# A change to a kernel

A Trainium2 kernel in raw Bass. Each change is traced through the code before it is run; then its result is given, and at the end why.

## The inputs

From the reference program:

~~~python
D_MODEL = 1024
BATCH = 1
SEQ = 256
DEPTH = 1
GLA_HEADS = 4
GLA_DK = D_MODEL // 8
GLA_DV = D_MODEL // 4
GLA_LOWRANK = 16
GLA_GATE_NORM = 16.0
GLA_CHUNK = 64
MOBA_HEADS = 8
MOBA_HD = D_MODEL // 8
MOBA_BLOCK = 256
MOBA_TOPK = 3
MOBA_Q_CHUNK = 16
ROPE_THETA = 500000.0
ROPE_DIM = MOBA_HD // 4
PEER_HEADS = 8
PEER_NKEYS = 128
PEER_N_EXPERTS = PEER_NKEYS * PEER_NKEYS
PEER_DKEY = 256
PEER_TOPK = 16
PEER_TOKEN_CHUNK = 128
DEEPNORM_ALPHA = (2.0 * DEPTH) ** 0.25
DEEPNORM_BETA = (8.0 * DEPTH) ** -0.25
LN_EPS = 1e-5
RMS_EPS = 1e-6
NEG_INF = -1e30
GLA_QK_W = GLA_HEADS * GLA_DK
GLA_V_W = GLA_HEADS * GLA_DV
MOBA_W = MOBA_HEADS * MOBA_HD
IN_SPLITS = (GLA_QK_W, GLA_QK_W, GLA_V_W, GLA_V_W, GLA_LOWRANK, MOBA_W, MOBA_W, MOBA_W, D_MODEL, D_MODEL)
IN_IS_VALUE = (False, False, True, False, False, False, False, True, False, False)
IN_WIDTH = sum(IN_SPLITS)
IN_SPLIT_POINTS = tuple(int(v) for v in np.cumsum(IN_SPLITS)[:-1])
def setup_inputs(seed: int = 0) -> dict:
    key = jax.random.key(seed)
    ks = jax.random.split(key, 16)
    f32 = jnp.float32
    def nrm(k, shape, s):
        return jax.random.normal(k, shape, f32) * s
    col_scale = jnp.concatenate([jnp.full((w,), DEEPNORM_BETA if is_v else 1.0, f32)
                                 for w, is_v in zip(IN_SPLITS, IN_IS_VALUE)])
    return {
        "x": nrm(ks[0], (BATCH, SEQ, D_MODEL), 1.0),
        "w_in": nrm(ks[1], (DEPTH, D_MODEL, IN_WIDTH), D_MODEL ** -0.5) * col_scale,
        "gla_w_decay": nrm(ks[2], (DEPTH, GLA_LOWRANK, GLA_QK_W), GLA_LOWRANK ** -0.5),
        "gla_b_decay": nrm(ks[3], (DEPTH, GLA_QK_W), 0.1),
        "gla_norm_g": 1.0 + nrm(ks[4], (DEPTH, GLA_DV), 0.02),
        "w_out": nrm(ks[5], (DEPTH, D_MODEL, D_MODEL), D_MODEL ** -0.5 * DEEPNORM_BETA),
        "ln1_g": 1.0 + nrm(ks[6], (DEPTH, D_MODEL), 0.02),
        "ln1_b": nrm(ks[7], (DEPTH, D_MODEL), 0.02),
        "peer_w_q": nrm(ks[8], (DEPTH, D_MODEL, PEER_HEADS * PEER_DKEY), D_MODEL ** -0.5),
        "peer_sub_keys": nrm(ks[9], (DEPTH, 2, PEER_NKEYS, PEER_DKEY // 2), (PEER_DKEY // 2) ** -0.5),
        "peer_u": nrm(ks[10], (DEPTH, PEER_N_EXPERTS, D_MODEL), D_MODEL ** -0.5),
        "peer_v": nrm(ks[11], (DEPTH, PEER_N_EXPERTS, D_MODEL), DEEPNORM_BETA),
        "ln2_g": 1.0 + nrm(ks[12], (DEPTH, D_MODEL), 0.02),
        "ln2_b": nrm(ks[13], (DEPTH, D_MODEL), 0.02),
    }
def setup_inputs(seed=0):
    import zlib
    import numpy as np
    out = dict(_drawn_inputs(seed))
    spreads = {}
    factors = {'gla_norm_g': 3.701, 'ln2_g': 2.89, 'ln2_b': 2.747}
    for name, (base, spread) in spreads.items():
        noise = np.random.default_rng([zlib.crc32(name.encode()), seed]).standard_normal(out[name].shape)
        drawn = base * np.exp(spread * noise) if base else spread * noise
        out[name] = __import__('jax').numpy.asarray(drawn.astype(out[name].dtype))
    for name, factor in factors.items():
        out[name] = (out[name] * factor).astype(out[name].dtype)
    return out
~~~

## The kernel

This version passes the check below. Parts that the changes do not touch are left out, as marked.

~~~python
import numpy as np
import concourse.bass as bass
from concourse import mybir
from concourse.alu_op_type import AluOpType as ALU
F32 = mybir.dt.float32
F32R = mybir.dt.float32r
BF16 = mybir.dt.bfloat16
U32 = mybir.dt.uint32
ACT = mybir.ActivationFunctionType
AX = mybir.AxisListType
P = 128
SEQ, D = 256, 1024
NT = SEQ // P
# ... lines 14 to 23 left out
PH, NK, TOPK = 8, 128, 16
PAIR_ROWS = ((0, 1, 16), (1, 3, 8), (3, 16, 4))
PAIRS = sum((end - first) * width for first, end, width in PAIR_ROWS)
# ... lines 27 to 43 left out
TILES_OUT = D // P
TILES_Q = PH * 2
TILES_U = NK
TILES_V = NK
T_OUT = TILES_IN
T_Q = T_OUT + TILES_OUT
T_U = T_Q + TILES_Q
T_V = T_U + TILES_U
# ... lines 52 to 58 left out
GLA_DS, GLA_STATE, GLA_OUT, GLA_SSQ, GLA_VAR = (53, 54, 55), (54, 55, 56), (56, 57), (57, 58), (58, 59)
GLA_SQRT, GLA_RMS = (59, 60), (60, 61)
GATE_B, TIMES_GATE_B, GATE_A = 56, (57, 58), 60
TAIL = 3
# ... lines 63 to 69 stand in the diff
LN2_BANKS = (2, 4)
LN2_LOADS, LN2_COPIES = 16, 14
QW = D // 4
NTMP = 2
CHUNKS = SEQ // BLK
SLOW_CHUNKS = 28
ONE_PER_TWO, ONE_PER_TILE = 32, 88
SEL_AT = (27, 87)
EXP_AT = (24, 83)
def after(c):
    if c < SLOW_CHUNKS:
        return ONE_PER_TWO + 2 * c + 1
    return ONE_PER_TILE + c - SLOW_CHUNKS
CHUNK_AFTER = {after(c): c for c in range(CHUNKS)}
FIRST_LATE = after(0) + 1
H_DONE = after(CHUNKS - 1) + 2
def late_tokens(u):
    return BLK * sum(after(c) < u for c in range(CHUNKS))
# ... lines 88 to 91 left out
class Tile:
    def __init__(self, first, i=None, per=0):
        self.first, self.i, self.per = first, i, per
        self.slot = first % NS
    def plus(self, n):
        return Tile(self.first + n, self.i, self.per)
    def number(self, add=0):
        return self.first + add if self.i is None else self.i * self.per + (self.first + add)
    def round(self, times=1, add=0):
        r = self.first // NS * times + add
        return r if self.i is None else self.i * (self.per // NS * times) + r
class Chain:
# ... lines 104 to 112 left out
    def step(self, ins):
        ins.then_inc(self.sem, 1)
        self.n += 1
    def wait(self):
        if self.i is None:
            self.eng.wait_ge(self.sem, self.n)
        else:
            hold(self.eng, self.sem, self.i * self.per + self.n, self.spare)
    def do(self, ins):
        self.step(ins)
        self.wait()
def head_at(step, m):
    h, odd = divmod(m - HEADS - HEAD_STEPS[step], 2)
# ... lines 126 to 129 left out
def layer(nc, x, xT, w_lr, w_tiles_in, w_tiles_out, w_tiles_q, w_tiles_u, w_tiles_v, w_decay,
          b_decay, norm_g, keysT, ln1_g, ln1_b, ln2_g, ln2_b, cos, sin, out):
    start = (nc.sbuf_base + 63) // 64 * 64
    at = [start]
    def place(name, shape, dt=F32, alias=None):
        size = int(np.prod(shape[1:])) * (2 if dt is BF16 else 4)
        offset = at[0] if alias is None else alias
        t = nc.alloc_sbuf_tensor_at(name, shape, dt, offset=offset)
        if alias is None:
            at[0] += (size + 31) // 32 * 32
        return t
    ring_at = at[0]
    raw = place("raw", [P, NS, W])
    wlo = place("wlo", [P, NS, W], F32R, alias=ring_at)
    whi = place("whi", [P, NS, W], F32R)
    act_at = at[0]
    ahi = place("ahi", [P, KC, SEQ], F32R)
# ... lines 147 to 152 stand in the diff
    mv = place("mv", [P, NT, 2])
    rstd = place("rstd", [P, NT])
    shift = place("shift", [P, 1])
    gate_warm = place("gate_warm", [P, 1])
    at[0] = (at[0] + 63) // 64 * 64
    work_at = at[0]
    proj = place("proj", [P, NT, PW])
    xraw_at = at[0]
    xraw = place("xraw", [P, KC, SEQ])
    rope_t = place("rope_t", [P, 4, 2 * MH, HALF])
    state = place("state", [P, NCH - 1, GH, GDV], alias=xraw_at)
# ... lines 164 to 172 left out
    zeros_at = at[0]
    attT = place("attT", [P, NT, GH, P])
    zeros = place("zeros", [P, CW + P], F32R, alias=zeros_at)
# ... lines 176 to 181 left out
    lrT = place("lrT", [GLR, SEQ])
# ... lines 183 to 191 left out
    assert at[0] <= nc.sbuf_usable_end, at[0]
    at[0] = work_at
    H = place("H", [P, NK, SEQ])
    row = SEQ * 4
    topi = place("topi", [P, 2, 2, P], U32, alias=work_at + 96 * row)
    pos = place("pos", [P, 2, P], U32, alias=work_at + 98 * row)
    posab = place("posab", [P, 2, 2, P], U32, alias=work_at + 104 * row)
    posf = place("posf", [P, 2, 2 * P], BF16, alias=work_at + 106 * row)
    topf = place("topf", [P, 2, 2 * P], BF16, alias=work_at + 107 * row)
    sel = place("sel", [P, 3, 2, P], alias=work_at + 108 * row)
# ... lines 202 to 228 stand in the diff
    names = ("raw_full0 raw_full1 raw_full2 raw_full3 raw_first zeros_ready hi_first lo_first in_xT0 in_xT1 in_xT2 in_xT3 in_lr in_x in_small "
             "in_ln1 in_ln2 hi_ready lo_ready lo_first_q tiles_used evac_act evac_dve consts "
             "act_split_hi act_split_lo lr_done lr_copied z_done z_read roped mo_tp mo_qk mo_s mo_max "
# ... lines 232 to 239 stand in the diff
    in_xT = [S[f"in_xT{n}"] for n in range(NS)]
    block = nc.Block()
    block.__enter__()
# ... lines 243 to 245 left out
    def _(sp):
        def load(tile, src, wait=True):
            if wait:
                sp.wait_ge(S["tiles_used"], tile.number(1 - NS))
            sp.dma_start(raw[:, tile.slot, :], src).then_inc(raw_full[tile.slot], 16)
        sp.dma_start(raw[:, 0, 0:CW], w_tiles_in[0, :, 0:CW]).then_inc(S["raw_first"], 16)
        sp.dma_start(raw[:, 0, CW:], w_tiles_in[0, :, CW:]).then_inc(raw_full[0], 16)
        for k in range(1, NS):
            load(Tile(k), w_tiles_in[k, :, :], wait=False)
        sp.dma_start(wlr[:, :, :], w_lr).then_inc(S["in_lr"], 16)
        for dst, src in ((wdec[:, :], w_decay), (bdec[:, :], b_decay), (rope_c[:, :, :], cos),
                         (rope_s[:, :, :], sin), (keys[:, :, :], keysT),
                         (gnorm[:, :], norm_g.to_broadcast([P, GDV]))):
            sp.dma_start(dst, src).then_inc(S["in_small"], 16)
        for first, n, src, skip in ((0, TILES_IN, w_tiles_in, 1), (T_OUT, TILES_OUT, w_tiles_out, 0),
                                    (T_Q, TILES_Q, w_tiles_q, 0), (T_U, TILES_U, w_tiles_u, 0),
# ... lines 262 to 265 left out
        for half in range(2):
            cols = slice(half * CW, (half + 1) * CW)
            sp.wait_ge(S["out_ready"], half + 1)
            sp.dma_start(out[P:2 * P, cols], xt[:, 1, cols]).then_inc(S["stored"], 16)
        sp.wait_ge(S["stored"], 32 * NT)
    @block.gpsimd
    def _(pool):
        own = Chain(pool, S["pool_own"], S["spare"])
        pool.memset(zeros[:, :].bitcast(F32), 0.0).then_inc(S["zeros_ready"], 1)
        pool.wait_ge(S["tiles_used"], 1)
# ... lines 276 to 283 left out
        own.step(pool.affine_select(out=ident[:, :], in_=ident[:, :], compare_op=ALU.not_equal, fill=1.0,
                                    base=0, pattern=[[-1, P]], channel_multiplier=1))
        for c in (0, 2):
            part = causal[:, c * P:(c + 1) * P]
            own.step(pool.affine_select(out=part, in_=part, compare_op=ALU.is_ge, fill=NEG, base=0,
                                        pattern=[[-1, P]], channel_multiplier=1))
        own.do(pool.affine_select(out=chunk_mask[:, :], in_=chunk_mask[:, :], compare_op=ALU.is_ge,
                                  fill=0.0, base=0, pattern=[[1, P]], channel_multiplier=-1))
        own.do(pool.memset(chunk_mask[0:GC, GC:P], 0.0))
        pool.sem_inc(S["consts"], 1)
        pool.wait_ge(S["tiles_used"], 4)
        pool.dma_start(xt[:, :, :], x.rearrange("(t p) d -> p t d", p=P)).then_inc(S["in_x"], 16)
        pool.dma_start(g1b[:, :], ln1_g.to_broadcast([P, D])).then_inc(S["in_ln1"], 16)
        pool.dma_start(b1b[:, :], ln1_b.to_broadcast([P, D])).then_inc(S["in_ln1"], 16)
        def rope():
            pool.wait_ge(S["in_small"], 96)
            for t in range(NT):
# ... lines 301 to 307 left out
                own.wait()
# ... lines 309 to 312 left out
        def ln_bias(b, done):
            for half in range(2):
                cols = slice(half * CW, (half + 1) * CW)
                pool.tensor_tensor(xt[:, 0, cols], xt[:, 0, cols], b[:, cols], ALU.add).then_inc(S[done], 1)
        for m in range(4 * LOOPED, T_Q - AHEAD):
            for t in range(NT):
                if m == TIMES_NORM[t]:
                    pool.wait_ge(S["gates_f"], 1)
                    r = proj[:, t, AT["r_a"]:AT["r_a"] + D].rearrange("p (h v) -> p h v", v=GDV)
                    pool.tensor_tensor(r, r, gnorm[:, None, :].to_broadcast([P, GH, GDV]), ALU.mult)\
                        .then_inc(S["gates_p"], 1)
                if m == TIMES_GATE_B[t]:
# ... lines 325 to 327 left out
                    pool.tensor_tensor(yb, yb, proj[:, t, AT["gate_b"]:AT["gate_b"] + D], ALU.mult)\
                        .then_inc(S["gates_p"], 1)
        def split_lo_q(tile):
            pool.wait_ge(S["hi_ready"], tile.number(1))
            pool.tensor_tensor(wlo[:, tile.slot, :], raw[:, tile.slot, :], whi[:, tile.slot, :].bitcast(F32),
                               ALU.subtract).then_inc(S["lo_first_q"], 1)
        split_lo_q(Tile(T_Q))
        pool.wait_ge(S["in_ln1"], 32)
        pool.wait_ge(S["ln_scaled"], 1)
        own.do(pool.tensor_tensor(xt[:, 0, :], xt[:, 0, :], g1b[:, :], ALU.mult))
        ln_bias(b1b, "ln_done0")
        split_lo_q(Tile(T_Q + 1))
# ... lines 340 to 354 stand in the diff
                pool.wait_ge(S["tiles_used"], T_V + LN2_LOADS + 4 * (4 * n + quarter))
                pool.dma_start(dst[:, cols], src[:, cols].to_broadcast([P, QW])).then_inc(S["in_ln2"], 16)
        pool.wait_ge(S["in_ln2"], 128)
        pool.wait_ge(S["ln_scaled"], 2)
        own.do(pool.tensor_tensor(xt[:, 0, :], xt[:, 0, :], g2b[:, :], ALU.mult))
        ln_bias(b2b, "out_ready0")
    @block.scalar
    def _(act):
        own = Chain(act, S["act_own"], S["spare"])
        def split_hi(tile):
            act.wait_ge(raw_full[tile.slot], tile.round(16, 16))
            act.activation(whi[:, tile.slot, :], raw[:, tile.slot, :], ACT.Copy)\
                .then_inc(S["hi_ready"], 1)
        def evac(c, bank, dst, reg):
            if reg:
                spare_hold(act, S["tiles_used"], c)
            else:
                act.wait_ge(S["tiles_used"], c)
            act.activation(dst, ps[:, bank, :], ACT.Copy).then_inc(S["evac_act"], 1)
        for k in range(NS):
            act.dma_start(xraw[:, 2 * k:2 * k + 2, :], xT[:, 2 * k:2 * k + 2, :]).then_inc(in_xT[k], 16)
        for k in range(NS):
            act.wait_ge(in_xT[k], 16)
            act.activation(ahi[:, 2 * k:2 * k + 2, :], xraw[:, 2 * k:2 * k + 2, :], ACT.Copy)\
                .then_inc(S["act_split_hi"], 1)
            if k == 0:
                for half, full in enumerate((S["raw_first"], raw_full[0])):
                    cols = slice(half * CW, (half + 1) * CW)
                    act.wait_ge(full, 16)
                    act.activation(whi[:, 0, cols], raw[:, 0, cols], ACT.Copy).then_inc(S["hi_first"], 1)
# ... lines 385 to 387 left out
        for k in range(8):
# ... lines 389 to 391 left out
            if k == 4:
                act.wait_ge(S["lr_done"], 1)
                act.activation(lrT[:, :], ps[0:GLR, 4, 0:SEQ], ACT.Copy).then_inc(S["lr_copied"], 1)
# ... lines 395 to 403 left out
        own.do(act.activation(l, l, ACT.Exp, scale=-1.0))
# ... lines 405 to 408 left out
        def y_high(b):
            act.wait_ge(S["y_tp"], b + 1)
            act.activation(ahi[:, 2 * b:2 * b + 2, :].rearrange("p k n -> p (k n)"), ps[:, Y_BANKS[b], :],
                           ACT.Copy).then_inc(S["act_split_hi"], 1)
        def gate_a_rest():
            act.wait_ge(S["tiles_used"], T_OUT)
# ... lines 415 to 417 left out
        for m in range(4 * LOOPED, T_OUT):
# ... lines 419 to 427 left out
            if h is not None:
                act.wait_ge(S["mo_tp"], h + 1)
                act.activation(qk[:, h % 2, :], ps[:, 4, :], ACT.Copy).then_inc(S["mo_qk"], 1)
# ... lines 431 to 459 left out
                act.wait_ge(S["tiles_used"], T_OUT - 4)
# ... lines 461 to 488 left out
        for k in range(TILES_OUT - AHEAD + 1):
# ... lines 490 to 494 left out
            if k in (TILES_OUT - AHEAD - 2, TILES_OUT - AHEAD - 1):
# ... lines 496 to 498 left out
                for half in range(2):
                    act.activation(ps[:, LN1_BANKS[n] + half, :], (g1b, b1b)[n][:, half * CW:(half + 1) * CW], ACT.Copy)\
                        .then_inc(S["g1_ready"], 1)
        layer_norm(0, 0)
        ln_sqrt(0, 1)
        split_hi(Tile(T_Q + 1))
        for n in range(2 * NT):
            j, t = divmod(n, NT)
            act.wait_ge(S["x1_tp"], n + 1)
            act.activation(ahi[:, 4 * j:4 * j + 4, t * P:(t + 1) * P],
                           ps[:, OUTB[2 * t + j], :].rearrange("p (k n) -> p k n", n=P), ACT.Copy)\
                .then_inc(S["act_split_hi"], 1)
        split_hi(Tile(T_Q + 2))
        with act.Fori(0, TILES_Q // 4) as i:
            for k in range(4):
# ... lines 514 to 526 stand in the diff
                if tile.first - T_V >= NS:
                    act.wait_ge(S["tiles_used"], tile.number(1 - NS))
            else:
                spare_hold(act, S["tiles_used"], tile.number(1 - NS))
            src = H[:, n, :] if tile.i is None else H[:, bass.ds(n, 1), :].rearrange("p a n -> p (a n)")
            act.activation(hhi[:, tile.slot, :], src, ACT.Copy).then_inc(S["w_hi"], 1)
        for u in range(TILES_U):
            if u == 96:
                act.wait_ge(S["sel_tp"], NT)
            late = late_tokens(u)
            act.wait_ge(S["tiles_used"], T_U + u + 1)
# ... lines 538 to 550 stand in the diff
                    act.wait_ge(S["r_neg"], t + 1)
                    act.activation(gdiff[:, 1, :], gdiff[:, 1, :], ACT.Exp).then_inc(S["r_exp"], 1)
            if u >= H_DONE:
                act.wait_ge(S["g_used"], CHUNKS)
                split_h(Tile(T_V + u - H_DONE))
        act.wait_ge(S["merged"], TILES_U - FIRST_LATE)
# ... lines 557 to 559 left out
        def value_tiles(first, end):
            with act.Fori(first, end) as i:
# ... lines 562 to 567 left out
        for n, b in enumerate((g2b, b2b)):
            for half in range(2):
                act.activation(ps[:, LN2_BANKS[n] + half, :], b[:, half * CW:(half + 1) * CW], ACT.Copy)\
                    .then_inc(S["g2_ready"], 1)
# ... lines 572 to 579 left out
        for half in range(2):
            cols = slice(half * CW, (half + 1) * CW)
            act.wait_ge(S["out_ready0"], half + 1)
            act.dma_start(out[0:P, cols], xt[:, 0, cols]).then_inc(S["stored"], 16)
    @block.vector
    def _(dve):
        own = Chain(dve, S["dve_own"], S["spare"])
# ... lines 587 to 602 left out
                dve.sem_inc(S["lo_ready"], 1)
# ... lines 604 to 608 left out
                dve.wait_ge(S["tiles_used"], k + 1)
# ... lines 610 to 617 left out
        own.wait()
# ... lines 619 to 624 left out
                    spare_hold(dve, S["tiles_used"], tile.number(1))
                    dve.tensor_copy(proj[:, 1, bass.ds((i * 2 + k // 4) * CW, CW)],
                                    ps[:, 2 * (k // 4) + 1, :]).then_inc(S["evac_dve"], 1)
        def decay_sums():
# ... lines 629 to 639 left out
            own.wait()
# ... lines 641 to 652 left out
        def normalize(h):
# ... lines 654 to 656 left out
            own.wait()
# ... lines 658 to 664 left out
        def y_low(b):
            dve.wait_ge(S["act_split_hi"], NS + b + 1)
            dve.tensor_tensor(alo[:, 2 * b:2 * b + 2, :].rearrange("p k n -> p (k n)"), ps[:, Y_BANKS[b], :],
                              ahi[:, 2 * b:2 * b + 2, :].rearrange("p k n -> p (k n)").bitcast(F32),
                              ALU.subtract).then_inc(S["act_split_lo"], 1)
        def y(b):
# ... lines 671 to 674 left out
            own.wait()
# ... lines 676 to 679 left out
        def times_norm(t, heads):
# ... lines 681 to 685 left out
            own.wait()
        for m in range(4 * LOOPED, T_OUT):
# ... lines 688 to 703 left out
            for b in range(2):
                if m == GLA_QK[b]:
                    dve.wait_ge(S["gl_exp"], 1)
                    dve.wait_ge(S["gl_tp"], 1)
                    def part(n):
# ... lines 709 to 726 left out
            for n in range(1, NCH - 1):
                if m == GLA_STATE[n]:
                    dve.wait_ge(S["gl_ds"], n + 1)
                    for h in range(GH):
                        bank = DS_BANKS[n][h // 2]
# ... lines 732 to 735 left out
                    own.wait()
# ... lines 737 to 762 left out
                dve.wait_ge(S["tiles_used"], m + 1)
# ... lines 764 to 774 left out
        def norm(n, banks, gain, bank_done, gain_ready, tiles, done):
# ... lines 776 to 780 left out
            def variance(t):
                own.wait()
# ... lines 783 to 787 left out
            dve.wait_ge(S["half_done"], n + 1)
# ... lines 789 to 792 left out
            dve.scalar_tensor_tensor(out=shift[:, :], in0=mv[:, 0, 0:1], scalar=-1.0, in1=rstd[:, 0:1],
                                     op0=ALU.mult, op1=ALU.mult).then_inc(S["ln_shift"], 1)
            dve.wait_ge(S[bank_done], 2)
            total(1, 0)
            dve.wait_ge(S["tiles_used"], tiles)
# ... lines 798 to 806 left out
            for half, cols in enumerate(halves):
                dve.scalar_tensor_tensor(out=xt[:, 1, cols], in0=xt[:, 1, cols], scalar=rstd[:, 1:2],
                                         in1=ps[:, gain[1] + half, :], op0=ALU.mult, op1=ALU.add)\
                    .then_inc(S[done], 1)
        def x1_low():
            dve.sem_inc(S["lo_ready"], 2)
            for n in range(2 * NT):
                j, t = divmod(n, NT)
                dve.wait_ge(S["act_split_hi"], NS + 4 + n + 1)
                part = (slice(None), slice(4 * j, 4 * j + 4), slice(t * P, (t + 1) * P))
                dve.tensor_tensor(alo[part], ps[:, OUTB[2 * t + j], :].rearrange("p (k n) -> p k n", n=P),
                                  ahi[part].bitcast(F32), ALU.subtract).then_inc(S["act_split_lo"], 1)
# ... lines 819 to 822 left out
        def routing(t):
# ... lines 824 to 826 left out
            for h in range(PH):
                ids = topi[:, h // 4, 1, h % 4 * 2 * TOPK:(h % 4 + 1) * 2 * TOPK].rearrange("p (a k) -> p a k", a=2)
                at = pos[:, 1, h * TOPK:(h + 1) * TOPK]
                dve.wait_ge(S["sc_copied"], 2 * h + 2)
# ... lines 831 to 833 left out
                own.wait()
# ... lines 835 to 837 left out
                own.wait()
                for a in range(2):
                    own.step(dve.match_replace(s[a], top[:, a, 0:8], s[a], LOWEST))
                own.wait()
# ... lines 842 to 844 left out
                own.wait()
                for a in range(2):
                    own.step(dve_idx(ids[:, a, 8:16], top[:, a, 8:16], s[a]))
                at_pair = 0
                for first, end, width in PAIR_ROWS:
                    rows = end - first
                    pairs = cand[:, at_pair:at_pair + rows * width].rearrange("p (a b) -> p a b", b=width)
                    own.step(dve.tensor_tensor(pairs, top[:, 0, first:end, None].to_broadcast([P, rows, width]),
                                               top[:, 1, None, 0:width].to_broadcast([P, rows, width]), ALU.add))
                    at_pair += rows * width
                own.wait()
                yield
                own.do(dve_max(vals[:, h, 0:8], flat))
                own.do(dve_idx(at[:, 0:8], vals[:, h, 0:8], flat))
# ... lines 859 to 861 left out
                own.do(dve_idx(at[:, 8:16], vals[:, h, 8:16], flat))
                yield
            which = pos[:, 1, :]
            own.step(dve.tensor_copy(topf[:, 1, :].rearrange("p (q n) -> p q n", q=2), topi[:, :, 1, :]))
            own.step(dve.tensor_scalar(posab[:, 0, 1, :], which, 2, None, ALU.logical_shift_right))
            own.do(dve.tensor_scalar(posab[:, 1, 1, :], which, P - 1, None, ALU.bitwise_and))
# ... lines 868 to 874 stand in the diff
            own.do(dve.scalar_tensor_tensor(out=past, in0=unit, scalar=8.0, in1=past, op0=ALU.is_ge, op1=ALU.add))
            own.step(dve.tensor_tensor(unit, past, over, ALU.add))
            own.do(dve.tensor_tensor(twice, past, past4, ALU.add))
            own.do(dve.scalar_tensor_tensor(out=twice, in0=twice, scalar=2.0, in1=over, op0=ALU.mult, op1=ALU.add))
            own.do(dve.scalar_tensor_tensor(out=place_in, in0=twice, scalar=-4.0, in1=place_in, op0=ALU.mult,
                                            op1=ALU.add))
            own.do(dve.tensor_tensor(gdiff[:, 1, :].rearrange("p (h k) -> p h k", k=TOPK), vals,
                                     vals[:, :, 0:1].to_broadcast([P, PH, TOPK]), ALU.subtract))
            dve.sem_inc(S["r_neg"], 1)
            yield
            dve.wait_ge(S["iotas_ready"], 2)
            for a in range(2):
# ... lines 887 to 899 stand in the diff
            e = gdiff[:, 1, :].rearrange("p (h k) -> p h k", k=TOPK)
            own.do(dve.tensor_reduce(gsum[:, :], e, AX.X, ALU.add))
            own.do(dve.reciprocal(gsum[:, :], gsum[:, :]))
            own.do(dve.tensor_tensor(sel[:, 2, 1, :].rearrange("p (h k) -> p h k", k=TOPK), e,
                                     gsum[:, :, None].to_broadcast([P, PH, TOPK]), ALU.mult))
            dve.sem_inc(S["sel_done"], 1)
# ... lines 906 to 930 stand in the diff
            dve.wait_ge(S["hid_used"], u + 1)
            dve.wait_ge(S["g_used"], late // BLK)
            dve.tensor_tensor(H[:, u, 0:late], H[:, u, 0:late], gelu_late[:, u % NTMP, 0:late], ALU.mult)\
                .then_inc(S["merged"], 1)
        steps = routing(0)
        for k in range(TILES_Q):
            split_lo(Tile(T_Q + k + AHEAD))
            dve.wait_ge(S["sc_done"], k + 1)
            dve.tensor_copy(sc[:, k, :, :], ps[:, k % 2, 0:2 * NK].rearrange("p (t k) -> p t k", t=NT))\
                .then_inc(S["sc_copied"], 1)
# ... lines 941 to 943 left out
        def split_h(tile):
            n = tile.number(-T_V)
            if tile.i is None:
                dve.wait_ge(S["w_hi"], n + 1)
                src = H[:, n, :]
            else:
                dve.wait_ge(S["w_hi"], tile.number(1 - T_V))
                src = H[:, bass.ds(n, 1), :].rearrange("p a n -> p (a n)")
            dve.tensor_tensor(hlo[:, tile.slot, :], src, hhi[:, tile.slot, :].bitcast(F32), ALU.subtract)\
                .then_inc(S["w_lo"], 1)
        for u in range(TILES_U):
            if u >= FIRST_LATE:
                merge(u)
            c = CHUNK_AFTER.get(u)
            if c is not None:
                into_h(c)
            for t in range(NT):
                if u == SEL_AT[t] + 1:
                    take_sel(t)
            c = CHUNK_AFTER.get(u + 2)
            if c is not None:
                hots(c)
            split_lo(Tile(T_U + u + AHEAD))
            if u in EXP_AT:
                assert next(steps, True)
            if u == EXP_AT[0] + 1:
                steps = routing(1)
            for _ in range(routing_steps(int(u > EXP_AT[0]), TILES_Q + u)):
                next(steps, None)
            for t in range(NT):
                if u == EXP_AT[t] + 1:
                    gates(t)
            if u >= H_DONE:
                split_h(Tile(T_V + u - H_DONE))
        for k in range(4):
            split_h(Tile(T_V + k + AHEAD))
            split_lo(Tile(T_V + k + AHEAD))
        with dve.Fori(1, TILES_V // 4 - 1) as i:
# ... lines 982 to 988 left out
        norm(1, VB, LN2_BANKS, "out_bank", "g2_ready", T_END, "out_ready")
    @block.tensor
    def _(pe):
        def tile_ready(tile):
            pe.wait_ge(S["lo_ready"], tile.number(1))
# ... lines 994 to 1006 left out
                last.then_inc(S["tiles_used"], 1)
# ... lines 1008 to 1017 left out
        last.then_inc(S["tiles_used"], 1)
# ... lines 1019 to 1039 left out
        def turn(dst, src):
            return pe.transpose(dst, src, ident[:, :])
# ... lines 1042 to 1109 left out
        def gla_output(t):
            pe.wait_ge(S["gl_state"], t + 2)
            for h in range(GH):
                v = AT["v_a"] + h * GDV
                bank = ((6, 7), (4, 5))[t][h // 2]
# ... lines 1115 to 1173 left out
            out_half(tile, k, 1).then_inc(S["tiles_used"], 1)
        pe.wait_ge(S["act_split_lo"], NS + 4)
        for k in range(TILES_OUT - TAIL, TILES_OUT):
            tile = Tile(T_OUT + k)
            tile_ready(tile)
            for half in range(2):
                last = out_half(tile, k, 0, (half,))
                if k == TILES_OUT - 1:
                    last.then_inc(S[("x1_bank", "half_done")[half]], 1)
        for half in range(2):
# ... lines 1184 to 1186 left out
                    last.then_inc(S["tiles_used"], 1)
            if half == 0:
                last.then_inc(S["x1_bank"], 1)
        pe.wait_ge(S["lo_first_q"], 1)
        pe.wait_ge(S["ln_var"], 1)
        for n in range(WARM_LN):
            pe.matmul(ps[:, OUTB[1], :], ahi[:, 0, 0:P], whi[:, Tile(T_Q).slot, 0:CW], start=True, stop=True)
        for j in range(2):
            for t in range(NT):
                pe.wait_ge(S[("ln_done0", "ln_done")[t]], j + 1)
# ... lines 1197 to 1209 stand in the diff
        def scores(k, i=None):
            if i is None:
                pe.wait_ge(S["q_copied"], k + 1)
                if k >= 2:
                    pe.wait_ge(S["sc_copied"], k - 1)
            else:
                pe.wait_ge(S["q_copied"], i * 4 + (k + 1))
                pe.wait_ge(S["sc_copied"], i * 4 + (k - 1))
            for t in range(NT):
# ... lines 1219 to 1232 stand in the diff
            for a in range(3):
# ... lines 1234 to 1268 stand in the diff
                gate_tables(k // 2, k // 2)
        hidden(ONE_PER_TWO + 4, SEL_AT[1] + 1, 2, 2)
        sel_transposes(1)
        hidden(ONE_PER_TILE, after(CHUNKS - 1) + 1, 4, SLOW_CHUNKS)
        hidden(after(CHUNKS - 1) + 1, TILES_U)
        def values(tile, t, start, stop, halves=(0, 1)):
            tok = slice(t * P, (t + 1) * P)
            for half in halves:
                cols = slice(half * CW, (half + 1) * CW)
                o = ps[:, VB[2 * t + half], :]
                hh, hl = hhi[:, tile.slot, tok], hlo[:, tile.slot, tok]
                wh, wl = whi[:, tile.slot, cols], wlo[:, tile.slot, cols]
                pe.matmul(o, hh, wh, start=start, stop=False)
                pe.matmul(o, hh, wl, start=False, stop=False)
                last = pe.matmul(o, hl, wh, start=False, stop=stop)
            return last
        def values_ready(tile):
            pe.wait_ge(S["w_lo"], tile.number(1 - T_V))
            tile_ready(tile)
        pe.wait_ge(S["g_used"], CHUNKS)
        pe.wait_ge(S["selT_done"], NT)
        for k in range(4):
            tile = Tile(T_V + k)
            values_ready(tile)
            values(tile, 0, k == 0, False)
            values(tile, 1, k == 0, False).then_inc(S["tiles_used"], 1)
        with pe.Fori(1, TILES_V // 4 - 1) as i:
# ... lines 1296 to 1299 left out
                values(tile, 1, False, False).then_inc(S["tiles_used"], 1)
# ... lines 1301 to 1303 left out
            values(Tile(m), 1, False, False).then_inc(S["tiles_used"], 1)
        for m in range(T_END - TAIL, T_END):
            values_ready(Tile(m))
            for half in range(2):
                last = values(Tile(m), 0, False, m == T_END - 1, (half,))
                if m == T_END - 1:
                    last.then_inc(S[("out_bank", "half_done")[half]], 1)
        for half in range(2):
# ... lines 1312 to 1314 left out
                    last.then_inc(S["tiles_used"], 1)
            if half == 0:
                last.then_inc(S["out_bank"], 1)
# ... lines 1318 to 1362 left out
~~~

## The check

Each version is built for the chip and then run in the instruction-level simulator with its race detector on. The run must end, and the outputs must be finite and agree with the reference within bounds. A version can fail by a data race, a semaphore race, a deadlock, NaN or inf, wrong values, a read of memory that it has not written, or a refusal by the build. The simulator fills memory that was never written with NaN and refuses most reads of bytes that still belong to an earlier tile.

## Change 1, to the kernel above

~~~diff
--- before.py
+++ after.py
@@ -63,7 +63,7 @@
 Y_TURN, Y_LATE = T_OUT - 1, 1
 BLK = 4
 HOTS = 2
-RING = (0, 1)
+RING = (0, 4)
 SEL_BANKS = (6, 7)
 VB = (0, 1, 6, 7)
 LN1_BANKS = (2, 4)
@@ -147,6 +147,7 @@
     alo = place("alo", [P, KC, SEQ], F32R)
     xt = place("xt", [P, NT, D])
     ident = place("ident", [P, P])
+    keys_at = at[0]
     keys = place("keys", [P, 2, NK])
     iota = place("iota", [P, P])
     stats = place("stats", [P, NT, 2, 6])
@@ -202,27 +203,36 @@
     gdiff = place("gdiff", [P, 2, P], alias=work_at + 111 * row)
     sc = place("sc", [P, 2 * PH, NT, NK], alias=work_at + 112 * row)
     hot_at = at[0]
-    hot_i = place("hot_i", [P, HOTS, BLK, P])
-    hot_j = place("hot_j", [P, HOTS, BLK, P])
+    hot_j = place("hot_j", [P, HOTS, BLK, P], F32R)
+    hot_g = place("hot_g", [P, HOTS, BLK, 2, P], F32R)
     qs = place("qs", [P, 2, SEQ], alias=hot_at)
-    raw_ij = place("raw_ij", [P, HOTS, 2, P, BLK], BF16)
-    selT = place("selT", [P, 2, SEQ], BF16)
-    gateT = place("gateT", [P, SEQ])
+    raw_j = place("raw_j", [P, HOTS, P, BLK], BF16)
+    g_low = place("g_low", [P, BLK, P])
+    sel_i = place("sel_i", [P, SEQ], alias=keys_at)
+    sel_j = place("sel_j", [P, SEQ], BF16)
+    gate_hi = place("gate_hi", [P, SEQ], F32R)
+    gate_lo = place("gate_lo", [P, SEQ], F32R)
     iota4 = place("iota4", [P, P, BLK], BF16)
     iota16 = place("iota16", [P, TOPK], BF16)
     gelu_late = place("gelu_late", [P, NTMP, SEQ])
-    cand = place("cand", [P, PAIRS])
-    rank = place("rank", [P, 4, P], BF16)
-    hot16 = place("hot16", [P, 4 * TOPK, TOPK], BF16)
-    top = place("top", [P, 2, TOPK])
     gsum = place("gsum", [P, PH])
+    cand = place("cand", [P, PAIRS], alias=work_at + 99 * row + row // 2)
+    top = place("top", [P, 2, TOPK], alias=work_at + 99 * row + row // 2 + 352)
+    hot16 = place("hot16", [P, 4, 2, 2 * P], BF16, alias=work_at + 100 * row)
+    rank = place("rank", [P, 2, 2, 2, P], BF16, alias=work_at + 100 * row)
     assert at[0] <= nc.sbuf_usable_end, at[0]
     hhi = place("hhi", [P, NS, SEQ], F32R, alias=hot_at)
     hlo = place("hlo", [P, NS, SEQ], F32R, alias=hot_at + NS * SEQ * 4)
     g2b = place("g2b", [P, D], alias=act_at)
     b2b = place("b2b", [P, D], alias=act_at + D * 4)
     ps = nc.alloc_psum_tensor("ps", [P, 8, CW], F32)
-    HID = (2, 3, 4, 5)
+    HID = ((2, 0), (3, 0), (2, SEQ), (3, SEQ))
+    def hid(n, first=0, end=SEQ):
+        bank, base = HID[n]
+        return ps[:, bank, base + first:base + end]
+    def tables(c, part):
+        both = ps[:, RING[c % 2]:RING[c % 2] + 2, :].rearrange("p b (n a i) -> p (b n) a i", a=2, i=NK)
+        return both[:, :, part, :]
     Y_BANKS = (4, 5, 2, 3)
     DS_BANKS = ((4, 5), (6, 7), (4, 5))
     OUTB = (6, 7, 0, 1)
@@ -232,8 +242,8 @@
              "mo_exp mo_pt mo_ptc mo_o mo_out gl_l gl_sum gl_exp gl_tp gl_qk gl_mm gl_ks gl_att gl_ds "
              "gl_state gl_o gl_ssq gl_var gl_sqrt gates_f gates_p gate_a_ready y_ready y_tp ln_var "
              "ln_shift ln_scaled ln_sqrt ln_done x1_tp ln_done0 out_ready0 q_copied sc_done "
-             "sc_copied hid_used r_neg r_exp half_done x1_bank g1_ready out_bank g2_ready sel_done sel_tp selT_done iotas_ready hot_ready "
-             "hot_i_ready hot_j_ready g_done g_used merged w_hi w_lo out_ready stored dve_own "
+             "sc_copied hid_used r_neg r_exp half_done x1_bank g1_ready out_bank g2_ready sel_done sel_tp selT_done iotas_ready raw_j_ready "
+             "hot_j_ready hot_g_ready g_done g_low_ready g_used merged w_hi w_lo out_ready stored dve_own "
              "pool_own act_own spare ").split()
     S = {n: nc.alloc_semaphore(n) for n in names}
     raw_full = [S[f"raw_full{n}"] for n in range(NS)]
@@ -340,15 +350,19 @@
         pool.wait_ge(S["ln_done"], 2)
         pool.tensor_copy(iota16[:, :], iota[:, 0:TOPK]).then_inc(S["iotas_ready"], 1)
         pool.tensor_copy(iota4[:, :, :], iota[:, :, None].to_broadcast([P, P, BLK])).then_inc(S["iotas_ready"], 1)
-        def scale_j(c):
-            pool.wait_ge(S["hot_ready"], c + 1)
+        def scale_i(c):
             if c >= HOTS:
                 pool.wait_ge(S["g_done"], c + 1 - HOTS)
-            pool.tensor_tensor(hot_j[:, c % HOTS, :, :], raw_ij[:, c % HOTS, 1, :, :].rearrange("p j n -> p n j"),
-                               gateT[:, c * BLK:(c + 1) * BLK, None].to_broadcast([P, BLK, P]), ALU.mult)\
-                .then_inc(S["hot_j_ready"], 1)
+            for k in range(BLK):
+                token = slice(c * BLK + k, c * BLK + k + 1)
+                for part, gate in enumerate((gate_hi, gate_lo)):
+                    pool.tensor_scalar(hot_g[:, c % HOTS, k, part, :], iota[:, :], sel_i[:, token],
+                                       gate[:, token].bitcast(F32), ALU.is_equal, ALU.mult)\
+                        .then_inc(S["hot_g_ready"], 1)
         for c in range(CHUNKS):
-            scale_j(c)
+            if c % (CHUNKS // NT) == 0:
+                pool.wait_ge(S["selT_done"], c // (CHUNKS // NT) + 1)
+            scale_i(c)
         for n, (dst, src) in enumerate(((g2b, ln2_g), (b2b, ln2_b))):
             for quarter in range(4):
                 cols = slice(quarter * QW, (quarter + 1) * QW)
@@ -514,13 +528,18 @@
                 tile = Tile(T_Q + k, i, 4)
                 split_hi(tile.plus(AHEAD))
                 act.wait_ge(S["tiles_used"], tile.number(1))
-                act.activation(qs[:, k % 2, :], ps[:, HID[k], 0:SEQ], ACT.Copy).then_inc(S["q_copied"], 1)
-        def widen_i(c):
-            act.wait_ge(S["hot_ready"], c + 1)
+                act.activation(qs[:, k % 2, :], hid(k), ACT.Copy).then_inc(S["q_copied"], 1)
+        def widen_j(c):
+            act.wait_ge(S["raw_j_ready"], c + 1)
             if c >= HOTS:
                 act.wait_ge(S["g_done"], c + 1 - HOTS)
-            act.activation(hot_i[:, c % HOTS, :, :], raw_ij[:, c % HOTS, 0, :, :].rearrange("p i n -> p n i"), ACT.Copy)\
-                .then_inc(S["hot_i_ready"], 1)
+            act.activation(hot_j[:, c % HOTS, :, :], raw_j[:, c % HOTS, :, :].rearrange("p j n -> p n j"), ACT.Copy)\
+                .then_inc(S["hot_j_ready"], 1)
+        def take_low(c):
+            act.wait_ge(S["g_done"], c + 1)
+            if c > 0:
+                act.wait_ge(S["g_used"], c)
+            act.activation(g_low[:, :, :], tables(c, 1), ACT.Copy).then_inc(S["g_low_ready"], 1)
         def split_h(tile):
             n = tile.number(-T_V)
             if tile.i is None:
@@ -538,13 +557,16 @@
             if late > 0:
                 if u - FIRST_LATE >= NTMP:
                     act.wait_ge(S["merged"], u - FIRST_LATE - NTMP + 1)
-                last = act.activation(gelu_late[:, u % NTMP, 0:late], ps[:, HID[u % 4], 0:late], ACT.Gelu)
+                last = act.activation(gelu_late[:, u % NTMP, 0:late], hid(u % 4, 0, late), ACT.Gelu)
             if late < SEQ:
-                last = act.activation(H[:, u, late:SEQ], ps[:, HID[u % 4], late:SEQ], ACT.Gelu)
+                last = act.activation(H[:, u, late:SEQ], hid(u % 4, late), ACT.Gelu)
             last.then_inc(S["hid_used"], 1)
+            c = CHUNK_AFTER.get(u)
+            if c is not None:
+                take_low(c)
             c = CHUNK_AFTER.get(u + 1)
             if c is not None:
-                widen_i(c)
+                widen_j(c)
             split_hi(Tile(T_U + u + AHEAD))
             for t in range(NT):
                 if u == EXP_AT[t]:
@@ -868,7 +890,7 @@
             own.do(dve.tensor_copy(posf[:, 1, :].rearrange("p (a n) -> p a n", a=2), posab[:, :, 1, :]))
             yield
             unit, place_in = posf[:, 1, 0:P], posf[:, 1, P:2 * P]
-            past4, past, over, twice = (rank[:, n, :] for n in range(4))
+            past4, past, over, twice = (rank[:, n // 2, 1, n % 2, :] for n in range(4))
             own.step(dve.tensor_scalar(past4, unit, 4.0, None, ALU.is_ge))
             own.do(dve.tensor_scalar(over, unit, 8.0, 0.0, ALU.subtract, ALU.max))
             own.do(dve.scalar_tensor_tensor(out=past, in0=unit, scalar=6.0, in1=past4, op0=ALU.is_ge, op1=ALU.add))
@@ -887,13 +909,14 @@
                 for q in range(2):
                     half = slice(q * 64, (q + 1) * 64)
                     mine = topf[:, 1, q * P:(q + 1) * P].rearrange("p (h a m) -> p h a m", h=4, a=2)[:, :, a, None, :]
-                    own.do(dve.tensor_tensor(hot16[:, :, :], posf[:, 1, a * P + q * 64:a * P + (q + 1) * 64, None].to_broadcast([P, 64, TOPK]),
-                                             iota16[:, None, :].to_broadcast([P, 64, TOPK]), ALU.is_equal))
+                    where = posf[:, 1, a * P + q * 64:a * P + (q + 1) * 64].rearrange("p (h k) -> p h k", k=TOPK)
+                    hot = hot16[:, :, 1, :].rearrange("p h (k m) -> p h k m", m=TOPK)
+                    own.do(dve.tensor_tensor(hot, where[:, :, :, None].to_broadcast([P, 4, TOPK, TOPK]),
+                                             iota16[:, None, None, :].to_broadcast([P, 4, TOPK, TOPK]), ALU.is_equal))
                     yield
-                    hot = hot16[:, :, :].rearrange("p (h k) m -> p h k m", h=4)
                     own.do(dve.tensor_tensor(hot, hot, mine.to_broadcast([P, 4, TOPK, TOPK]), ALU.mult))
                     yield
-                    own.do(dve.tensor_reduce(sel[:, a, 1, half], hot16[:, :, :], AX.X, ALU.add))
+                    own.do(dve.tensor_reduce(sel[:, a, 1, half].rearrange("p (h k) -> p h k", k=TOPK), hot, AX.X, ALU.add))
                     yield
         def gates(t):
             dve.wait_ge(S["r_exp"], t + 1)
@@ -906,25 +929,29 @@
         def take_sel(t):
             dve.wait_ge(S["sel_tp"], t + 1)
             toks = slice(t * P, (t + 1) * P)
-            own.step(dve.tensor_copy(selT[:, :, toks], ps[:, SEL_BANKS[t], 0:2 * P].rearrange("p (a n) -> p a n", a=2)))
-            own.do(dve.tensor_copy(gateT[:, toks], ps[:, SEL_BANKS[t], 2 * P:3 * P]))
+            i, j, gate = (ps[:, SEL_BANKS[t], a * P:(a + 1) * P] for a in range(3))
+            own.step(dve.tensor_copy(sel_j[:, toks], j))
+            own.step(dve.tensor_copy(sel_i[:, toks], i))
+            own.do(dve.tensor_copy(gate_hi[:, toks], gate))
+            own.do(dve.tensor_tensor(gate_lo[:, toks], gate, gate_hi[:, toks].bitcast(F32), ALU.subtract))
             dve.sem_inc(S["selT_done"], 1)
         def hots(c):
             if c >= HOTS:
-                dve.wait_ge(S["hot_i_ready"], c + 1 - HOTS)
                 dve.wait_ge(S["hot_j_ready"], c + 1 - HOTS)
             toks = slice(c * BLK, (c + 1) * BLK)
-            dve.tensor_tensor(raw_ij[:, c % HOTS, :, :, :], iota4[:, None, :, :].to_broadcast([P, 2, P, BLK]),
-                              selT[:, :, toks][:, :, None, :].to_broadcast([P, 2, P, BLK]), ALU.is_equal)\
-                .then_inc(S["hot_ready"], 1)
+            dve.tensor_tensor(raw_j[:, c % HOTS, :, :], iota4[:, :, :],
+                              sel_j[:, None, toks].to_broadcast([P, P, BLK]), ALU.is_equal)\
+                .then_inc(S["raw_j_ready"], 1)
         def into_h(c):
             there = after(c) + 1
-            dve.wait_ge(S["g_done"], c + 1)
+            dve.wait_ge(S["g_low_ready"], c + 1)
+            toks = slice(c * BLK, (c + 1) * BLK)
+            high, low = (g.rearrange("p n i -> p i n") for g in (tables(c, 0), g_low[:, :, :]))
+            own.step(dve.tensor_tensor(low[:, 0:there, :], high[:, 0:there, :], low[:, 0:there, :], ALU.add))
+            own.step(dve.tensor_tensor(H[:, there:NK, toks], high[:, there:NK, :], low[:, there:NK, :], ALU.add))
             dve.wait_ge(S["hid_used"], there)
-            toks = slice(c * BLK, (c + 1) * BLK)
-            g = ps[:, RING[c % 2], :].rearrange("p (n i) -> p i n", i=NK)
-            dve.tensor_copy(H[:, there:NK, toks], g[:, there:NK, :])
-            dve.tensor_tensor(H[:, 0:there, toks], H[:, 0:there, toks], g[:, 0:there, :], ALU.mult)\
+            own.wait()
+            dve.tensor_tensor(H[:, 0:there, toks], H[:, 0:there, toks], low[:, 0:there, :], ALU.mult)\
                 .then_inc(S["g_used"], 1)
         def merge(u):
             late = late_tokens(u)
@@ -1197,13 +1224,13 @@
                 for k in range(4):
                     last = turn(ps[:, OUTB[2 * t + j], k * P:(k + 1) * P], xt[:, t, (4 * j + k) * P:(4 * j + k + 1) * P])
                 last.then_inc(S["x1_tp"], 1)
-        def by_tokens(tile, bank, first=False):
+        def by_tokens(tile, slot, first=False):
             tile_ready(tile)
             for k in range(KC):
                 if first and k % 4 == 0:
                     pe.wait_ge(S["act_split_lo"], NS + 6 + k // 2)
                 cols = slice(k * P, (k + 1) * P)
-                o = ps[:, bank, 0:SEQ]
+                o = hid(slot)
                 wh, wl = whi[:, tile.slot, cols], wlo[:, tile.slot, cols]
                 last = three(o, wh, wl, ahi[:, k, :], alo[:, k, :], k == 0, k == KC - 1)
             last.then_inc(S["tiles_used"], 1)
@@ -1219,14 +1246,14 @@
                 last = pe.matmul(ps[:, k % 2, t * P:(t + 1) * P], qs[:, k % 2, t * P:(t + 1) * P], keys[:, k % 2, :],
                                  start=True, stop=True)
             last.then_inc(S["sc_done"], 1)
-        by_tokens(Tile(T_Q), HID[0], True)
+        by_tokens(Tile(T_Q), 0, True)
         pe.wait_ge(S["lo_first_q"], 2)
         for k in range(4):
-            by_tokens(Tile(T_Q + k + 1), HID[(k + 1) % 4])
+            by_tokens(Tile(T_Q + k + 1), (k + 1) % 4)
             scores(k)
         with pe.Fori(1, TILES_Q // 4) as i:
             for k in range(4):
-                by_tokens(Tile(T_Q + k + 1, i, 4), HID[(k + 1) % 4])
+                by_tokens(Tile(T_Q + k + 1, i, 4), (k + 1) % 4)
                 scores(k, i)
         def sel_transposes(t):
             pe.wait_ge(S["sel_done"], t + 1)
@@ -1234,35 +1261,38 @@
                 last = turn(ps[:, SEL_BANKS[t], a * P:(a + 1) * P], sel[:, a, 1, :])
             last.then_inc(S["sel_tp"], 1)
         def gate_tables(b, n, i=None):
+            each = 2 * BLK
             if i is None:
-                done, used = n + 1, n + 1 - len(RING)
+                done, scaled, used = n + 1, (n + 1) * each, n + 1 - len(RING)
             else:
                 done, used = i * n[0] + (n[1] + 1), i * n[0] + (n[1] + 1 - len(RING))
-            pe.wait_ge(S["hot_i_ready"], done)
+                scaled = i * (n[0] * each) + (n[1] + 1) * each
             pe.wait_ge(S["hot_j_ready"], done)
+            pe.wait_ge(S["hot_g_ready"], scaled)
             if i is not None or used > 0:
                 pe.wait_ge(S["g_used"], used)
             for k in range(BLK):
-                last = pe.matmul(ps[:, RING[b], k * P:(k + 1) * P], hot_j[:, b, k, :], hot_i[:, b, k, :],
-                                 start=True, stop=True)
+                bank, base = RING[b] + k // 2, k % 2 * 2 * NK
+                last = pe.matmul(ps[:, bank, base:base + 2 * NK], hot_j[:, b, k, :],
+                                 hot_g[:, b, k, :, :].rearrange("p a i -> p (a i)"), start=True, stop=True)
             last.then_inc(S["g_done"], 1)
         def hidden(first, end, chunks=0, base=0):
             with pe.Fori(first // 4, end // 4) as i:
                 for k in range(4):
                     pe.wait_ge(S["hid_used"], i * 4 + (k - 3))
-                    by_tokens(Tile(T_U + k, i, 4), HID[k])
+                    by_tokens(Tile(T_U + k, i, 4), k)
                     if chunks == 4 or chunks == 2 and k % 2 == 1:
                         n = k if chunks == 4 else k // 2
                         gate_tables(n % 2, (chunks, base + n - first // 4 * chunks), i)
         for k in range(1, 4):
-            by_tokens(Tile(T_U + k), HID[k])
+            by_tokens(Tile(T_U + k), k)
         hidden(4, SEL_AT[0] + 1)
         sel_transposes(0)
         hidden(SEL_AT[0] + 1, ONE_PER_TWO)
         for k in range(4):
             m = ONE_PER_TWO + k
             pe.wait_ge(S["hid_used"], m - 3)
-            by_tokens(Tile(T_U + m), HID[k])
+            by_tokens(Tile(T_U + m), k)
             if k == 0:
                 pe.wait_ge(S["sc_copied"], TILES_Q)
             if k % 2 == 1:
~~~

### Trace

1. Hunks in order.
   - RING becomes (0, 4), with each entry now a pair of banks.
   - `keys_at` is recorded, and `sel_i` aliases `keys`.
   - `hot_j`/`hot_g` become F32R. `raw_j`, `g_low`, `sel_j`, `gate_hi` and `gate_lo` are new. `cand`, `top`, `hot16` and `rank` move into H rows 99 to 103.
   - HID packs four slots into banks 2 and 3. `tables(c, part)` views two banks.
   - Semaphores: `raw_j_ready`, `hot_g_ready` and `g_low_ready` are new; `hot_ready` and `hot_i_ready` go.
   - Pool: `scale_i` replaces `scale_j`.
   - ACT: `widen_j` and `take_low`; Gelu reads `hid(...)`.
   - DVE: `rank`/`hot16` views, `take_sel`, `hots`, `into_h`.
   - PE: `by_tokens` takes a slot; `gate_tables` writes 256 columns per token.

2. Space. With NS=4, W=1024, KC=8: raw 16384, whi 16384, ahi 8192, alo 8192, xt 8192, ident 512, keys 1024, iota 512, stats 96 and four 32-byte items give 59616, rounded to 59648. H adds 131072, giving 190720. New items are 4096+8192+2048+2048+512+1024+1024+1024+32+2048+32 = 22080, total 212800. The old items come to 21024. Against 208 KiB = 212992, 192 bytes remain if the base is 0. The printed lines do not give the base; nothing shows an overflow.

3. Aliases in H. Rows are 1024 bytes; second halves belong to tokens 128..255. `cand` (336 bytes) and `top` (128 bytes, at +352) sit inside the second half of row 99. `pos` ends with row 98. `hot16[:, :, 1, :]` takes the second halves of rows 100..103; `rank[:, n // 2, 1, n % 2, :]` those of 100 and 101. `posab` starts at row 104. Could `into_h(0)` at u=33 overwrite these while `routing(1)` runs? It writes tokens 0..3, first halves only. Could Gelu at u=99 do so? ACT holds at `if u == 96: act.wait_ge(S["sel_tp"], NT)`, which follows `sel_done` of t=1. `rank` is fully consumed by `own.do` before `hot16` is written.

4. `sel_i` over `keys`. The last reader of `keys` is `scores(15)` on PE. `take_sel(0)` waits `sel_tp` ≥ 1, posted by a later PE transpose, and matmuls finish in program order. `sel_i` is 1024 bytes, exactly the size of `keys`.

5. `hot_j` and `hot_g`. `qs` lies inside `hot_j`; `widen_j(0)` waits `raw_j_ready`, behind `take_sel(0)`, hence behind the scores. `hhi` covers the 4096 bytes of `hot_j`, `hlo` half of `hot_g`; `split_h` follows `act.wait_ge(S["g_used"], CHUNKS)`. Pool reads `sel_i`, `gate_hi`, `gate_lo` after `selT_done` 1 at c=0 and 2 at c=32; `take_sel` increments only after its chain wait. `gate_lo` reads one PSUM input and one SBUF input, which is legal. Pool touches SBUF only.

6. Counts in `gate_tables`. Pool posts 2*BLK = 8 per chunk. Unrolled n=0 waits `hot_g_ready` 8. In the loop from 36 with chunks=2, base=2, i=9, n=0: n[1] = 2-18 = -16; done = 18-15 = 3, scaled = 144-120 = 24, used = 18-17 = 1. Chunk 2 needs exactly 3, 24 and 1. For c=63 at u=123 (i=30, chunks=4, first=88, base=28), n[1] = 28+3-88 = -57; done = 64, scaled = 512, used = 62. These agree.

7. Table banks. Chunk 0 uses banks 0 and 1, guarded by `sc_copied` TILES_Q; chunk 1 uses 4 and 5, last used by the norm gain and behind `ln_done`. `take_low(c)` on ACT finishes before DVE starts `into_h(c)` (`g_low_ready` c+1), so the two readers never share a bank at once. PE rewrites after `g_used`. `g_low` has one buffer, guarded by `act.wait_ge(S["g_used"], c)`. In `into_h`, both own steps finish at `own.wait()` before the last product posts `g_used`.

8. Deadlock question. At u=88 (c=28) ACT does Gelu, then waits `g_done` 29, which PE posts after tile 88 using `hot_j` widened at u=87. `g_used` 28 comes from DVE iteration 87. DVE at 88 waits `g_low_ready` 29, then issues `hots(30)`, needed by ACT at u=89. No edge points backward, so no cycle appears. `late` counts in `merge` are met by DVE's own earlier `into_h`.

9. Hidden slots. HID is (2,0), (3,0), (2,256), (3,256), so tiles u and u+2 share a bank. In the Q phase, `by_tokens` for Q tile k+2 follows `scores(k)`, which waited `q_copied` k+1; the copy of tile k is over. Data in the neighbour slot survives the next `start`: tile u's accumulation is complete, and clearing bits leaves data alone.

10. Does anything order ACT's Gelu of u before PE's write of u+2? The unrolled line `by_tokens(Tile(T_U + k), k)` for k=2 has no `hid_used` wait. In `hidden`, `pe.wait_ge(S["hid_used"], i * 4 + (k - 3))` for tile u+2 demands u-1, so Gelu u-2 is done, not Gelu u. The old four-bank layout needed only that.

11. Could `tile_ready` supply the missing edge? AHEAD follows from printed lines: DVE's last `split_h` in the U loop is T_V+127-125 = T_V+2 (H_DONE = 123+2), and the next is T_V+AHEAD, so AHEAD is 3. Tile u+2's `split_hi` therefore sits at ACT iteration u-1, after Gelu u-1 and before Gelu u. DVE's `split_lo` for it is at iteration u-1, where `merge(u-1)`, called only from `FIRST_LATE` on, waits `hid_used` u. Neither reaches Gelu u. Gate waits reach no further: in the 36..87 stretch, tile 38 follows chunk 2's tables (issued after tile 37), whose `hot_j` was widened at ACT iteration 36, so some tiles gain the edge. Plain tiles 2 to 31 gain none.

12. Concretely, for u=0 PE writes bank 2 columns 256..511 for T_U+2 while ACT may still read bank 2 columns 0..255 for T_U+0. Both span all quadrants. The Trainium skill's PSUM page states that a TensorE write and a ScalarE read of one bank and quadrant collide even at disjoint columns, and that guards belong per bank. In usual timing Gelu u finishes during tile u+1, so actual overlap is unlikely; by ordering, the pair is open. The bytes are disjoint, so a detector working by bytes would not object.

13. Weighing. Arithmetic, aliases, counts and waits elsewhere close. The one open fault is the shared bank of hidden tiles u and u+2, first met at T_U+2 against Gelu 0. The forecast is a data race of the bank-conflict kind, with sizeable doubt because the bytes are disjoint and timing normally separates them.

Verdict before the run: it fails with a data race (chance of passing: 45 in 100).

### Result

The version failed with a data race.

~~~text
PsumBankConflict: PSUM bank conflict (core 0): PE WRITE(ps) and the earlier Activation READ(ps) both use PSUM bank 2, partitions 0-31, and nothing orders them: the earlier instruction is Activation instruction #197 and engine PE is only synchronized with Activation instructions through #196.
Prior Instruction I-1435 : ACT Activation wait:S[tiles_used]>=89 out=[dt.float32@H_98_set:[[32768, 128], [1, 256]]] in=[dt.float32@ps_set+1024:[[4096, 128], [1, 256]], 0, 1, 0] func=ActivationFunctionType.Gelu  update:S[hid_used]++1
Current Instruction I-6657 :  PE Matmult wait:S[lo_ready]>=91 out=[dt.float32@ps_set+1280:[[4096, 128], [1, 256]]] in=[dt.float32r@ahi_52_set:[[2048, 128], [1, 256]], dt.float32r@whi_51_set+2048:[[4096, 128], [1, 128]]] start_tensor_calc=True stop_tensor_calc=False tile_size=(128, 128) tile_position=(0, 0) 
~~~

## Trying a fix

Steps 10 to 12 found it: PE's `lo_ready` 91 is tile 90, hidden tile 2, writing `ps` from element 1280. ACT's `tiles_used` 89 is tile 88, `Gelu` 0, reading from 1024. Both are bank 2. Every hidden tile m must wait until `Gelu` m-2 posts `hid_used` m-1.

~~~diff
--- before.py
+++ after.py
@@ -1280,5 +1280,5 @@
             with pe.Fori(first // 4, end // 4) as i:
                 for k in range(4):
-                    pe.wait_ge(S["hid_used"], i * 4 + (k - 3))
+                    pe.wait_ge(S["hid_used"], i * 4 + (k - 1))
                     by_tokens(Tile(T_U + k, i, 4), k)
                     if chunks == 4 or chunks == 2 and k % 2 == 1:
@@ -1286,4 +1286,6 @@
                         gate_tables(n % 2, (chunks, base + n - first // 4 * chunks), i)
         for k in range(1, 4):
+            if k > 1:
+                pe.wait_ge(S["hid_used"], k - 1)
             by_tokens(Tile(T_U + k), k)
         hidden(4, SEL_AT[0] + 1)
@@ -1292,5 +1294,5 @@
         for k in range(4):
             m = ONE_PER_TWO + k
-            pe.wait_ge(S["hid_used"], m - 3)
+            pe.wait_ge(S["hid_used"], m - 1)
             by_tokens(Tile(T_U + m), k)
             if k == 0:
~~~

All three places that issue hidden tiles now wait for the last reader of their bank; tiles 0 and 1 are covered by `q_copied` in `scores(14)` and `scores(15)`. `Gelu` m-2 needs tables and merges only from iterations before m, and the hold at 96 is released before tile 88, so no deadlock should arise. No space or count changes. The remaining risk is a second fault in the table path, hidden until now by the early stop. Chance of passing: 86 in 100.

The patched version passed the check.

The pass confirms that ordering tile m after `Gelu` m-2 cures the fault; the patched version was not run on a chip. It gives up the overlap of tile m with `Gelu` m-2, which the shared bank forbids, and keeps the packed layout. "Every hidden tile m must wait" is too wide: tiles 0 and 1 have no such `Gelu`, as the forecast allows. "All three places that issue hidden tiles" leaves one out: the last pass of the Q loop, `by_tokens(Tile(T_Q + k + 1, i, 4), (k + 1) % 4)` with i=3 and k=3, issues hidden tile 0. The three hunks were not tested singly.

## Why change 1 failed

The deciding rule is in the Trainium skill's PSUM page and in the message: two engines on one bank and quadrant need an order, even at disjoint columns. Before the change each of the four slots had its own bank, so the m-3 wait, which covers tile m-4, was enough, and the unrolled tiles 1 to 3 met no earlier `Gelu` in their banks. On a chip an actual overlap would raise `PSUM_COLLISION` and may return wrong data; whether these two overlap was not run.

The trace in hindsight. The forecast was right. Steps 10 to 12 decided it, and step 12 named the exact pair. Step 11's "Gate waits reach no further" is too wide, as its own tile 38 shows: there the wait for `hot_j` does reach Gelu 36. No such wait covers T_U+2, so the conclusion is unharmed. The sums 22080, 21024 and 212800 and the counts 3/24/1 and 64/512/62 recount. Step 2's total rested on an unprinted base; the build gave a program, which settles that the space sufficed. Step 7 misnames what banks 4 and 5 held: `LN1_BANKS` is (2, 4) and ACT copies `(g1b, b1b)[n]`, so they held the bias `b1b`, and the gain was in 2 and 3; the order it reads there is unharmed. Step 12's guess that overlap was unlikely was unsupported by a run. Its doubt about a detector working by bytes is settled: for two engines in PSUM the check works by bank and partitions. The patched version keeps the table, alias and count logic of steps 3 to 8 and passed, so the check bears those readings out.

To carry over. When accumulators are packed two to a PSUM bank, recount every wait that frees a slot by bank and quadrant rather than by column: a wait written for reuse four tiles later does not by itself order a write two tiles later against another engine's read of the neighbouring half.
